# A change to a kernel

A Trainium2 kernel in Tile. Each change is traced through the code before it is run; then its result is given, and at the end why.

## The inputs

From the reference program:

~~~python
D_MODEL = 2048
BATCH = 1
SEQ = 256
DEPTH = 1
N_BRANCH = 4
BRANCH_WIDTH = D_MODEL // 4
LRU_WIDTH = BRANCH_WIDTH
LRU_BLOCKS = 8
LRU_BLOCK_DIM = LRU_WIDTH // LRU_BLOCKS
LRU_CONV = 4
LRU_C = 8.0
POOL_WIDTH = BRANCH_WIDTH
POOL_WINDOWS = (2, 4, 8, 16)
POOL_GROUPS = 4
POOL_GROUP_DIM = POOL_WIDTH // POOL_GROUPS
SCONV_WIDTH = BRANCH_WIDTH
SCONV_K = 3
ATTN_HEADS = 8
HEAD_DIM = BRANCH_WIDTH // ATTN_HEADS
ATTN_WIDTH = ATTN_HEADS * HEAD_DIM
Q_BLOCK = 128
D_FF = 4 * D_MODEL
EPS = 1e-6
IN_SIZES = (LRU_WIDTH, POOL_WIDTH, 3 * SCONV_WIDTH, 3 * ATTN_WIDTH, ATTN_HEADS, N_BRANCH * D_MODEL)
N_IN = sum(IN_SIZES)
HEAD_DIM_2 = 64
A_HEADS = 8
A_WIDTH = A_HEADS * HEAD_DIM_2
DILATED_PAIRS = ((128, 1), (512, 4), (2048, 16))
B_WIDTH = 512
CONV_WIDTH = 31
C_Q_HEADS = 16
C_KV_HEADS = 2
C_WIDTH = C_Q_HEADS * HEAD_DIM_2
C_WINDOW = 128
MIX_WIDTH = A_WIDTH + B_WIDTH + C_WIDTH
IN_WIDTH = sum(IN_WIDTHS)
D_FF_2 = -(-(8 * D_MODEL) // (3 * 256)) * 256
BLOCK = 128
def setup_inputs(seed=0):
    out = dict(first_inputs(seed))
    for name, value in second_inputs(seed + 1).items():
        if name != "x":
            out[name + "_2"] = value
    return out
def setup_inputs(seed=0):
    import zlib
    import numpy as np
    out = dict(_drawn_inputs(seed))
    spreads = {}
    factors = {'lru_br': 8.0,
     'lru_bi': 8.0,
     'q_norm_g': 4.522,
     'k_norm_g': 4.631,
     'norm1_g_2': 8.0,
     'a_q_g_2': 8.0,
     'a_k_g_2': 8.0,
     'conv_b_2': 26.001,
     'conv_ln_g_2': 45.395,
     'conv_ln_b_2': 43.936,
     'c_q_g_2': 8.0,
     'c_k_g_2': 8.0,
     'c_sinks_2': 129.716,
     'norm2_g_2': 6.291}
    for name, (base, spread) in spreads.items():
        noise = np.random.default_rng([zlib.crc32(name.encode()), seed]).standard_normal(out[name].shape)
        drawn = base * np.exp(spread * noise) if base else spread * noise
        out[name] = __import__('jax').numpy.asarray(drawn.astype(out[name].dtype))
    for name, factor in factors.items():
        out[name] = (out[name] * factor).astype(out[name].dtype)
    return out
~~~

## The kernel

This version passes the check below. Parts that the changes do not touch are left out, as marked.

~~~python
from contextlib import ExitStack
import numpy as np
import concourse.bass as bass
import concourse.tile as tile
from concourse import mybir
from concourse._compat import with_exitstack
F32 = mybir.dt.float32
F32R = mybir.dt.float32r
I32 = mybir.dt.int32
AF = mybir.ActivationFunctionType
ALU = mybir.AluOpType
AX = mybir.AxisListType
D = 2048
S = 256
FF1 = 8192
FF2 = 5632
BIG = 1.0e30
AHEAD = 120
RATE1 = 1.6
RATE2 = 1.0
RATE3 = 1.7
PEBACK = -1
LAG = 4
PACED = ('ln_gen', 'cq_gen', 'attn_head')
EPS = 1e-6
WINDOWS = (2, 4, 8, 16)
PACK = [
    ("g_mix", 16), ("g_mlp", 16), ("g_n1", 16), ("g_n2", 16),
    ("lru_cw", 16), ("lru_cb", 4), ("lru_br", 4), ("lru_bi", 4), ("lru_lam", 4),
    ("pool_scale", 4), ("sconv_w", 12), ("forget_b", 1),
    ("q_g", 1), ("k_g", 1), ("aq_g", 1), ("ak_g", 1), ("cq_g", 1), ("ck_g", 1),
    ("conv_w", 124), ("conv_b", 4), ("ln_g", 4), ("ln_b", 4), ("sinks", 16),
]
CONST = [
    ("ident", 128), ("m0", 128), ("m1", 256), ("ma0", 128), ("ma1", 256), ("mc1", 256),
    ("strip", 32), ("onehot", 8), ("gm", 6), ("cnt", 64),
]
def _offsets(spec):
    out, o = {}, 0
    for n, w in spec:
        out[n] = (o, w)
        o += w
    return out, o
PACK_AT, PACK_W = _offsets(PACK)
CONST_AT, CONST_W = _offsets(CONST)
class Side:
    def __init__(self, rate, tc, cuts):
        self.rate, self.credit, self.q = rate, 0.0, []
        self.tc, self.cuts, self.ends = tc, cuts, []
    def add(self, g):
        self.q.append(g)
        return g
    def step(self, g):
        if g.__name__ in PACED:
            with ExitStack() as st:
                st.enter_context(self.tc.issue_after(self.cuts[-1]))
                if PEBACK >= 0:
                    st.enter_context(self.tc.issue_after(self.ends[-1 - PEBACK]))
                c = next(g, None)
        else:
            c = next(g, None)
        if c is None:
            self.q.remove(g)
        return c
    def turn(self):
        self.credit = min(self.credit + self.rate, 2 * self.rate)
        for g in list(self.q):
            if self.credit <= 0:
                break
            self.credit -= self.step(g) or 0.0
    def finish(self, *gens):
        while any(g in self.q for g in gens or list(self.q)):
            for g in list(gens or self.q):
                if g in self.q:
                    self.step(g)
@with_exitstack
def two_blocks(ctx: ExitStack, tc: tile.TileContext, a: dict, out: bass.AP):
    nc = tc.nc
    act, dve, pe, pool = nc.scalar, nc.vector, nc.tensor, nc.gpsimd
    const = ctx.enter_context(tc.tile_pool(name="const", bufs=1))
    big = ctx.enter_context(tc.tile_pool(name="big", bufs=3))
    rawp = ctx.enter_context(tc.tile_pool(name="rawp", bufs=4))
    hip = ctx.enter_context(tc.tile_pool(name="hip", bufs=3))
    lop = ctx.enter_context(tc.tile_pool(name="lop", bufs=3))
    t1 = ctx.enter_context(tc.tile_pool(name="t1", bufs=4))
    tiny = ctx.enter_context(tc.tile_pool(name="tiny", bufs=4))
    mmp = ctx.enter_context(tc.tile_pool(name="mmp", bufs=2, space=bass.MemoryType.PSUM))
    auxp = ctx.enter_context(tc.tile_pool(name="auxp", bufs=2, space=bass.MemoryType.PSUM))
    res = const.tile([128, 16, S], F32, name="res")
    pack = const.tile([128, PACK_W], F32, name="pack")
    con = const.tile([128, CONST_W], F32, name="con")
    ones = const.tile([128, 128], F32, name="ones")
    rb = const.tile([128, S], F32, name="rb")
    sqacc = const.tile([128, S], F32, name="sqacc")
    rc = const.tile([128, 2, 1], F32, name="rc")
    r2 = const.tile([128, 2, 1], F32, name="r2")
    def P(name, i=0, n=None):
        o, w = PACK_AT[name]
        return pack[:, o + i:o + i + (n or 1)]
    def C(name, i=0, n=None):
        o, w = CONST_AT[name]
        return con[:, o + i:o + i + (w if n is None else n)]
    ident = C("ident")
    cuts, his = [], []
    side = Side(RATE1, tc, cuts)
    def aux(shape, name):
        return auxp.tile(shape, F32, tag="aux", name=name)
    def tmp(name="tm"):
        return t1.tile([128, S], F32, tag="tm", name=name)
    def th_tile(name="th"):
        return t1.tile([128, S], F32, tag="th", name=name, bufs=6)
    def load(src, shape, ahead=AHEAD):
        raw = rawp.tile(shape, F32, tag="raw", name="raw")
        hi = hip.tile(shape, F32R, tag="hi", name="hi")
        lo = lop.tile(shape, F32R, tag="lo", name="lo")
        with tc.high_priority(offset=ahead):
            nc.sync.dma_start(out=raw, in_=src)
            his.append(act.activation(hi, raw, AF.Copy).ins)
            cuts.append(dve.tensor_sub(lo, raw, hi).ins)
        return hi, lo
    def k_tile(ps, hi, lo, x, first, last, wide):
        if wide:
            if last:
                pe.matmul(ps[:, :S], lo, x[:, :S], start=False, stop=False)
            e = pe.matmul(ps, hi, x, start=first, stop=last)
            return e if last else pe.matmul(ps[:, :S], lo, x[:, :S], start=False, stop=False)
        else:
            pe.matmul(ps[:, :S], hi, x[:, :S], start=first, stop=False)
            pe.matmul(ps[:, :S], hi, x[:, S:], start=False, stop=False)
            return pe.matmul(ps[:, :S], lo, x[:, :S], start=False, stop=last)
    def group(w, xs, wide, k0=0, ks=None, ps=None, part=(True, True), cut=8):
        ks = list(range(16)) if ks is None else ks
        if ps is None:
            ps = mmp.tile([128, 512], F32, tag="mm", name="ps")
        for h in range(0, len(ks), cut):
            kk = ks[h:h + cut]
            n = len(kk)
            hi, lo = load(w[:, k0 + kk[0]:k0 + kk[0] + n], [128, n, 128])
            for i, k in enumerate(kk):
                e = k_tile(ps, hi[:, i], lo[:, i], xs[:, k], part[0] and h + i == 0, part[1] and h + i == len(ks) - 1, wide)
            side.ends.append(e.ins)
            side.turn()
        return ps
    def scaled(ps, r, out_ap, wide):
        if wide:
            s = tmp("s")
            act.activation(s, ps[:, S:], AF.Copy)
            dve.tensor_add(s, ps[:, :S], s)
            dve.tensor_mul(out_ap, s, r)
        else:
            dve.tensor_mul(out_ap, ps[:, :S], r)
    def split(dst, k, src):
        act.activation(dst[:, k, :S], src, AF.Copy)
        dve.tensor_sub(dst[:, k, S:], src, dst[:, k, :S])
    def split_scaled(dst, k, src, g, on_act=True):
        if on_act:
            e = act.activation(dst[:, k, :S], src, AF.Identity, scale=g)
        else:
            e = dve.tensor_scalar(dst[:, k, :S], src, g, None, op0=ALU.mult)
        f = dve.scalar_tensor_tensor(dst[:, k, S:], src, g, dst[:, k, :S], op0=ALU.mult, op1=ALU.subtract)
        return e.ins, f.ins
# ... lines 162 to 186 left out
        act.activation(e, m, AF.Exp, scale=-1.0)
# ... lines 188 to 203 left out
    def tiny_rsqrt(v, n, eng=None):
        return rsqrt(v, lambda dt: tiny.tile([128, 2, n], dt, tag="crs", name="crs", bufs=8), eng)
    def columns(ps, tiles, rhs):
        n = rhs.shape[-1]
        for i, t in enumerate(tiles):
            for h in range(2):
                pe.matmul(ps[:, h, n * i:n * i + n], t[:, 128 * h:128 * h + 128], rhs, start=True, stop=True)
    def inv_rms(sq, width, eng=None):
        ps = aux([128, 2, 1], "cps")
        columns(ps, [sq], ones[:, 0:1])
        v = tiny.tile([128, 2, 1], F32, tag="cv", name="v")
        dve.tensor_scalar(v, ps, 1.0 / width, EPS, op0=ALU.mult, op1=ALU.add)
        return tiny_rsqrt(v, 1, eng)
    def head_rms(ps, n):
        v = tiny.tile([128, 2, n], F32, tag="hv", name="hv")
        for h in range(2):
            dve.tensor_scalar(v[:, h], ps[:, h], r2[:, h], EPS, op0=ALU.mult, op1=ALU.add)
        y = tiny_rsqrt(v, n, pool)
        o = tiny.tile([128, 2, n], F32, tag="ho", name="ho")
        for h in range(2):
            pool.tensor_scalar(o[:, h], y[:, h], rc[:, h], None, op0=ALU.mult)
        return o
    def spread(c, name):
        pb = aux([128, S], name)
        for h in range(2):
            pe.matmul(pb[:, 128 * h:128 * h + 128], c[:, h].to_broadcast([128, 128]), ident, start=True, stop=True)
        return pb
    def norm(between=None):
        y = inv_rms(sqacc, D)
        dve.tensor_copy(rc, y)
        if between is not None:
            between()
        act.activation(rb, spread(y, "pb"), AF.Copy)
        dve.tensor_mul(r2, y, y)
    def square_in(r, first):
        if first:
            act.activation(sqacc, r, AF.Square)
        else:
            q = tmp("q")
            act.activation(q, r, AF.Square)
            dve.tensor_add(sqacc, sqacc, q)
    def residual(j, ps, scale, wide, g, dst, first):
        r = res[:, j]
        dve.scalar_tensor_tensor(r, ps[:, :S], scale, r, op0=ALU.mult, op1=ALU.add)
        if wide:
            dve.scalar_tensor_tensor(r, ps[:, S:], scale, r, op0=ALU.mult, op1=ALU.add)
        if g is not None:
            split_scaled(dst, j, r, g)
            square_in(r, first)
    def head_rows(tiles, pool_, got, there=None):
        n = len(tiles)
        while there is not None and len(there) < n - 2:
            yield 0.0
        ps = aux([2 * n, S], "hps")
        for j, t in enumerate(tiles):
            while there is not None and len(there) <= j:
                yield 0.0
            sq = tmp("sq")
            act.activation(sq, t, AF.Square)
            pe.matmul(ps, C("strip", 16 - 2 * j, 2 * n), sq, start=j == 0, stop=j == n - 1)
            if j % 2:
                yield 0.1
        rows = pool_.tile([2 * n, S], F32, tag=f"hrow{n}", name="hrow")
        act.activation(rows, ps, AF.Copy)
        yield 0.1
        ct = aux([128, 2, 2 * n], "ct")
        for h in range(2):
            pe.transpose(ct[:, h], rows[:, 128 * h:128 * h + 128], ident[0:2 * n, 0:2 * n])
        y = head_rms(ct, 2 * n)
        for _ in range(LAG):
            yield 0.1
        rt = aux([2 * n, S], "rt")
        for h in range(2):
            pe.transpose(rt[:, 128 * h:128 * h + 128], y[:, h], ident)
        act.activation(rows, rt, AF.Copy)
        got.append(rows)
        yield 0.1
    def head_scale(rows, j, pool_):
        ps = aux([128, S], "hsc")
        n = rows.shape[0]
        es = pool_.tile([n, 2, 64], F32, tag="es", name="es", bufs=2)
        pool.tensor_copy(es, ident[0:n, 2 * j:2 * j + 2].unsqueeze(2).to_broadcast([n, 2, 64]))
        pe.matmul(ps, es, rows, start=True, stop=True)
        return ps
    def scale_qk(qt, kt, g, rows, nq, pool_):
        for j in range(nq):
            dve.tensor_mul(qt[j], qt[j], head_scale(rows, j, pool_))
            dve.scalar_tensor_tensor(kt[j], kt[j], g, head_scale(rows, nq + j, pool_), op0=ALU.mult, op1=ALU.mult)
            yield 0.7
    def attn_head(att, h, qt, kt, v, m0, m1, dst, kd, ready, pair, scale=None, init=None, cum=None, sinks=None, pts=None, v_ok=True):
        while not ready():
            yield 0.0
        sc = scale() if scale is not None else None
        cm = cum() if cum is not None else None
        lg = auxp.tile([128, 512], F32, tag="lg", name="lg", bufs=4)
        sl = slice(64 * h, 64 * h + 64)
        seg = (slice(0, 128), slice(128, 384))
        for b in (1, 0):
            n = 128 * b + 128
            pe.matmul(lg[:, seg[b]], qt[sl, 128 * b:128 * b + 128], kt[sl, 0:n], start=True, stop=cm is None)
            if cm is not None:
                pe.matmul(lg[:, seg[b]], cm[0][:, 128 * b:128 * b + 128], cm[1][:, 0:n], start=False, stop=True)
        yield 0.2 if cm is not None else 0.0
        sp = att.tile([128, 384], F32, tag="sp", name="sp", bufs=4)
        mn = tiny.tile([128, 2], F32, tag="mn", name="mn", bufs=6)
        sm = tiny.tile([128, 2], F32, tag="sm", name="sm", bufs=6)
        for b in (1, 0):
            dve.tensor_tensor_reduce(
                sp[:, seg[b]], lg[:, seg[b]], (m0, m1)[b], 1.0 if sc is None else sc[:, b],
                3.0e38 if init is None else init, op0=ALU.add, op1=ALU.min, accum_out=mn[:, b:b + 1])
            act.activation(sp[:, seg[b]], sp[:, seg[b]], AF.Exp, bias=mn[:, b:b + 1], scale=-1.0, accum_out=sm[:, b:b + 1])
        yield 0.85
        if sinks is not None:
            dd = tiny.tile([128, 2], F32, tag="dd", name="dd")
            act.activation(dd, mn, AF.Exp, bias=sinks)
            dve.tensor_add(sm, sm, dd)
        rs = tiny.tile([128, 2], F32, tag="rcp", name="rcp", bufs=6)
        dve.reciprocal(rs, sm)
        for b in range(2):
            dve.tensor_scalar(sp[:, seg[b]], sp[:, seg[b]], rs[:, b:b + 1], None, op0=ALU.mult)
        yield 0.5
        if not pair:
            pair.append(att.tile([128, 2, 384], F32, tag="pts", name="pts", bufs=1 if cum is not None else 2) if pts is None else pts)
        pt = pair[0]
        for i in range(3):
            pe.transpose(lg[:, 128 * i:128 * i + 128], sp[:, 128 * i:128 * i + 128], ident)
        act.activation(pt[:, h], lg[:, 0:384], AF.Copy)
        pair.append(h)
        yield 0.0
        if h:
            while not v_ok or len(pair) < 3:
                yield 0.0
            o = (lg if pts is None else auxp.tile([128, 512], F32, tag="lg", name="lgo", bufs=4))[:, 0:S]
            for c0, p0, kb, st, en in ((0, 0, 0, True, True), (128, 128, 0, True, False), (128, 256, 1, False, True)):
                for i in range(2):
                    pe.matmul(o[64 * i:64 * i + 64, c0:c0 + 128], v(i, kb), pt[:, i, p0:p0 + 128], start=st, stop=en)
            split(dst, kd, o)
            yield 0.4
    def moving(w, xs, n):
        ps = [mmp.tile([128, 512], F32, tag="mm", name=f"mv{h}") for h in range(2)]
        for i in range(8):
            hi, lo = load(w[i], [128, 2, n])
            for k in range(2):
                kk = 2 * i + k
                for h in range(2):
                    xh = xs[:, kk, 128 * h:128 * h + 128]
                    xl = xs[:, kk, S + 128 * h:S + 128 * h + 128]
                    pe.matmul(ps[h][:, :n], xh, hi[:, k], start=kk == 0, stop=False)
                    pe.matmul(ps[h][:, :n], xh, lo[:, k], start=False, stop=False)
                    e = pe.matmul(ps[h][:, :n], xl, hi[:, k], start=False, stop=kk == 15)
            side.ends.append(e.ins)
            side.turn()
        return ps
    act.dma_start(out=pack, in_=a["pack"])
    warm = const.tile([128, 1], F32, name="warm")
# ... lines 359 to 361 left out
    for i in range(8):
        nc.sync.dma_start(out=res[:, 2 * i:2 * i + 2], in_=a["xT"][:, 2 * i:2 * i + 2])
        wf.append(load(a["w_0"][i], [128, 4, 128], 0))
    pool.memset(ones, 1.0)
    xs = big.tile([128, 16, 512], F32R, tag="big", name="xs")
    at = []
    for k in range(16):
        at.append(split_scaled(xs, k, res[:, k], P("g_mix", k), on_act=k % 4 != 3 and k != 0))
    ph = ExitStack()
    ph1 = ph.enter_context(tc.tile_pool(name="ph1", bufs=1))
    def p1(name, dt=F32):
        return ph1.tile([128, S], dt, tag=name, name=name)
    ab = big.tile([128, 18, S], F32, tag="big", name="ab")
    q_t = [ab[:, j] for j in range(4)]
    k_t = [ab[:, 4 + j] for j in range(4)]
    v_t = ab[:, 8:12].rearrange("p (h c) t -> p h (c t)", h=2)
    wri = ab[:, 12:16].rearrange("p a (b c) -> p (a b) c", b=2)
    wpl = ab[:, 16:18].rearrange("p a (b c) -> p (a b) c", b=2)
    ps_f, ps_q = (mmp.tile([128, 512], F32, tag="mm", name=n) for n in ("ps_f", "ps_q"))
    for k in range(16):
        hi, lo = wf[k // 2]
        for i, ps in enumerate((ps_f, ps_q)):
            e = k_tile(ps, hi[:, 2 * i + k % 2], lo[:, 2 * i + k % 2], xs[:, k], k == 0, k == 15, False)
    side.ends.append(e.ins)
    zf = p1("u")
    act.activation(zf, ps_f[:, :S], AF.Copy)
    act.activation(q_t[0], ps_q[:, :S], AF.Copy)
    nc.sync.dma_start(out=con, in_=a["con"])
    def project(j):
        act.activation(q_t[j] if j < 4 else k_t[j - 4], group(a["w_in"][20 + j], xs, False)[:, :S], AF.Copy)
    project(1)
    with tc.issue_after(his[-2]), tc.issue_after(cuts[-2]):
        for i in range(8):
            sq2 = ph1.tile([128, 2, S], F32, tag="thr", name="sq2", bufs=2)
            act.activation(sq2, res[:, 2 * i:2 * i + 2], AF.Square)
            if i == 0:
                dve.tensor_add(sqacc, sq2[:, 0], sq2[:, 1])
            else:
                dve.tensor_add(sqacc, sqacc, sq2[:, 0])
                dve.tensor_add(sqacc, sqacc, sq2[:, 1])
    project(2)
    with tc.issue_after(side.ends[-2]):
        norm(lambda: project(3))
    cums = []
    def forget_gen():
        z = zf
        dve.tensor_mul(z, z, rb)
        dve.tensor_scalar(z, z, P("forget_b"), None, op0=ALU.add)
        yield 0.6
        l1 = []
        yield from log1p_exp_neg_abs(z, lambda dt: ph1.tile([128, S], dt, tag="rs", name="lf", bufs=4), l1)
        dve.scalar_tensor_tensor(z, z, 0.0, l1[0], op0=ALU.min, op1=ALU.subtract)
        yield 0.35
        cum = p1("tt")
        dve.tensor_tensor_scan(cum, ones[:, 0:1].to_broadcast([128, S]), z, 0.0, op0=ALU.mult, op1=ALU.add)
        chi = p1("av", F32R)
        act.activation(chi, cum, AF.Copy)
        dve.tensor_sub(cum, cum, chi)
        yield 0.9
        cl, cr = p1("cl", F32R), p1("cr")
        dve.tensor_scalar(z, chi, C("gm", 0, 1), C("gm", 2, 1), op0=ALU.mult, op1=ALU.add)
        dve.scalar_tensor_tensor(cl, cum, C("gm", 1, 1), z, op0=ALU.mult, op1=ALU.add)
        dve.tensor_scalar(z, chi, C("gm", 3, 1), C("gm", 5, 1), op0=ALU.mult, op1=ALU.add)
        dve.scalar_tensor_tensor(cr, cum, C("gm", 4, 1), z, op0=ALU.mult, op1=ALU.add)
        cums.extend((cl, cr))
        yield 1.1
    gqk = tiny.tile([128, 1], F32, tag="gqk", name="gqk")
    dve.scalar_tensor_tensor(gqk, P("q_g"), -0.125, P("k_g"), op0=ALU.mult, op1=ALU.mult)
    ready, v_ok = [], []
    def qk_gen(pool_, there, ready):
        rows = []
        yield from head_rows(q_t + k_t, pool_, rows, there)
        for c in scale_qk(q_t, k_t, gqk, rows[0], 4, pool_):
            ready.append(1)
            yield c
    there = []
    side.add(forget_gen())
    side.add(qk_gen(ph1, there, ready))
    there.extend(range(4))
    for j in range(4, 8):
        project(j)
        there.append(j)
    ys = big.tile([128, 16, 512], F32R, tag="big", name="ys")
    def head1(j, h, pair):
        def cum():
            crh = ph1.tile([128, S], F32R, tag="crh", name="crh", bufs=4)
            dve.tensor_scalar(crh, cums[1], C("onehot", 2 * j + h, 1), None, op0=ALU.mult)
            return cums[0], crh
        return attn_head(ph1, h, q_t[j], k_t[j], lambda i, kb: v_t[:, kb, 128 * j + 64 * i:128 * j + 64 * i + 64],
                         C("m0"), C("m1"), ys, 12 + j, lambda: len(ready) > j and cums, pair, cum=cum, v_ok=v_ok)
    for j in range(4):
        pair = []
        for h in range(2):
            side.add(head1(j, h, pair))
    mv = moving(a["w_v"], xs, 512)
    for h in range(2):
        act.activation(v_t[:, h], mv[h], AF.Identity, scale=rc[:, h])
    v_ok.append(1)
    nc.sync.dma_start(out=wri, in_=a["lru_w"])
    nc.sync.dma_start(out=wpl, in_=a["pool_w"])
    late = ExitStack()
    late.enter_context(tc.issue_after(cuts[-1]))
    sp4 = tiny.tile([128, 4], F32, tag="sp4", name="sp4")
    l4 = []
    for _ in log1p_exp_neg_abs(P("lru_lam", 0, 4), lambda dt: tiny.tile([128, 4], dt, tag="l4", name="l4"), l4):
# ... lines 467 to 470 left out
    sp4n = tiny.tile([128, 4], F32, tag="sp4n", name="sp4n")
    dve.tensor_scalar(sp4n, sp4, -1.0, None, op0=ALU.mult)
    hbr = tiny.tile([128, 8], F32, tag="hbr", name="hbr")
    dve.tensor_scalar(hbr, P("lru_br", 0, 8), 0.5, None, op0=ALU.mult)
    late.close()
    def lru_gen(j, xa):
        u = p1("u")
        act.activation(u, xa[:, 0:S], AF.Identity, scale=P("lru_cw", j), bias=P("lru_cb", j))
        for k in range(1, 4):
            dve.scalar_tensor_tensor(u, xa[:, k:k + S], P("lru_cw", 4 * k + j), u, op0=ALU.mult, op1=ALU.add)
        yield 1.05
        pr = aux([128, 2, S], "pr")
        thr = ph1.tile([128, 2, S], F32, tag="thr", name="thr", bufs=2)
        for i in range(2):
            pe.matmul(pr[:, i], wri[:, 4 * i + j], u, start=True, stop=True)
            act.activation(thr[:, i], pr[:, i], AF.Tanh, scale=0.5, bias=hbr[:, 4 * i + j:4 * i + j + 1])
        tt = p1("tt")
        act.activation(tt, thr[:, 0], AF.Tanh, scale=sp4[:, j:j + 1], bias=sp4[:, j:j + 1])
        av = p1("av")
        act.activation(av, thr[:, 0], AF.Exp, scale=sp4n[:, j:j + 1], bias=sp4n[:, j:j + 1])
        yield 0.05
        dve.scalar_tensor_tensor(u, thr[:, 1], 1.0, u, op0=ALU.add, op1=ALU.mult)
# ... lines 493 to 495 left out
        y = rsqrt(tt, lambda dt: ph1.tile([128, S], dt, tag="rs", name="rs", bufs=4))
# ... lines 497 to 501 left out
    def pool_gen(j, xp):
        win = WINDOWS[j]
        cur, sh = xp, 1
        while sh < win:
            nx = ph1.tile([128, S + 16], F32, tag="pad2", name="nx", bufs=2)
# ... lines 507 to 521 left out
    def sconv_gen(j, zc, gb):
        cv = p1("u")
        act.activation(cv, zc[:, 0:S], AF.Identity, scale=P("sconv_w", j))
        for k in range(1, 3):
            dve.scalar_tensor_tensor(cv, zc[:, k:k + S], P("sconv_w", 4 * k + j), cv, op0=ALU.mult, op1=ALU.add)
        dve.tensor_mul(cv, cv, gb)
        yield 1.05
        split(ys, 8 + j, cv)
        yield 0.35
    seq = []
    def in_turn(n):
        for i in range(n):
            while len(seq) <= i:
                yield 0.0
            yield from seq[i]
    side.add(in_turn(12))
    for j in range(4):
        xa = ph1.tile([128, S + 3], F32, tag="pad", name="xa", bufs=3)
# ... lines 540 to 542 left out
    for j in range(4):
        zc = ph1.tile([128, S + 2], F32, tag="pad", name="zc", bufs=3)
# ... lines 545 to 553 left out
    for j in range(4):
        xp = ph1.tile([128, S + 16], F32, tag="pad", name="xp", bufs=3)
# ... lines 556 to 559 left out
    for j in range(16):
# ... lines 561 to 566 left out
        if j == 0:
            side.finish()
            ph.close()
            mg = big.tile([128, 16, 512], F32R, tag="big", name="mg")
        for hb in range(2):
            hi, lo = load(a["w_b"][j][:, 8 * hb:8 * hb + 8], [128, 8, 128])
            for i in range(2):
                n = (3, 0, 2, 1)[2 * hb + i]
                pb = auxp.tile([128, S], F32, tag="lg", name="pbr", bufs=4)
# ... lines 576 to 578 left out
                dve.scalar_tensor_tensor(g, g, 1.0, pb, op0=ALU.add, op1=ALU.mult)
                if hb or i:
                    dve.tensor_add(ths[0], ths[0], g)
        split(mg, j, ths[0])
    xs = big.tile([128, 16, 512], F32R, tag="big", name="xs1")
    for j in range(16):
        residual(j, group(a["w_out"][j], mg, True), 0.5, True, P("g_mlp", j), xs, j == 0)
    norm()
    def up1(c):
        t = big.tile([128, 16, 512], F32R, tag="big", name="a1")
        for i in range(16):
            u = tmp("uu")
            scaled(group(a["w_up"][16 * c + i], xs, True), rb, u, True)
            dve.scalar_tensor_tensor(u, u, 0.0, u, op0=ALU.max, op1=ALU.mult)
            split(t, i, u)
        return t
    def down1(c, t):
        last = c == 3
        nx = big.tile([128, 16, 512], F32R, tag="big", name="xs2") if last else None
        for j in range(16):
            residual(j, group(a["w_down"][j], t, True, k0=16 * c), 1.0, True, P("g_n1", j) if last else None, nx, j == 0)
        return nx
    ts = {0: up1(0), 1: up1(1)}
# ... lines 602 to 606 left out
    xs = down1(3, ts[3])
    norm()
    W2 = a["w_in2"]
    mix = big.tile([128, 16, 512], F32R, tag="big", name="mix")
    ph = ExitStack()
    ph2 = ph.enter_context(tc.tile_pool(name="ph2", bufs=1))
    cwh = ph2.tile([128, 124], F32, name="cwh")
    dve.tensor_scalar(cwh, P("conv_w", 0, 124), 0.5, None, op0=ALU.mult)
    lnh = ph2.tile([128, 8], F32, name="lnh")
    dve.tensor_scalar(lnh, P("ln_g", 0, 8), 0.5, None, op0=ALU.mult)
    onesw = ph2.tile([128, 128], F32, name="onesw")
    pool.memset(onesw, 1.0 / 512)
    nsk = ph2.tile([128, 16], F32, name="nsk")
    dve.tensor_scalar(nsk, P("sinks", 0, 16), -1.0, None, op0=ALU.mult)
    yb = ph2.tile([128, 4, S], F32, name="yb")
    ab = big.tile([128, 31, S], F32, tag="big", name="ab2")
    q_t = [ab[:, j] for j in range(4)]
    k_t = [ab[:, 4 + j] for j in range(4)]
    v_t = ab[:, 8:12].rearrange("p (h c) t -> p h (c t)", h=2)
    cq_t, ckp = ab[:, 12:20], ab[:, 20:22]
    ptx = ph2.tile([128, 3, S], F32, name="ptx")
    pt_t = [x.rearrange("p a t -> p (a t)").rearrange("p (h x) -> p h x", h=2)
            for x in (ab[:, 22:25], ab[:, 25:28], ab[:, 28:31], ptx)]
    side.rate = RATE2
    hps = []
    def conv_gen(j):
        while len(hps) <= j:
            yield 0.0
        hp = hps[j]
        y = yb[:, j]
        act.activation(y, hp[:, 0:S], AF.Identity, scale=cwh[:, j:j + 1], bias=P("conv_b", j))
        for k in range(1, 31):
            dve.scalar_tensor_tensor(y, hp[:, k:k + S], cwh[:, 4 * k + j:4 * k + j + 1], y, op0=ALU.mult, op1=ALU.add)
            if k % 2 == 0:
                yield 0.7
    def ln_gen():
        for j in range(4):
            yield from conv_gen(j)
        mu = aux([128, S], "mu")
        for j in range(4):
            pe.matmul(mu, onesw, yb[:, j], start=j == 0, stop=j == 3)
        yield 0.05
        va = ph2.tile([128, S], F32, name="va")
        for j in range(4):
            dve.tensor_sub(yb[:, j], yb[:, j], mu)
            if j == 0:
                act.activation(va, yb[:, j], AF.Square)
            else:
                q = tmp("vq")
                act.activation(q, yb[:, j], AF.Square)
                dve.tensor_add(va, va, q)
            yield 0.7
        lc = inv_rms(va, 512, pool)
        for _ in range(LAG):
            yield 0.1
        lb = spread(lc, "lb")
        act.activation(va, lb, AF.Copy)
        yield 0.05
        for j in range(4):
            y = yb[:, j]
            dve.tensor_mul(y, y, va)
            act.activation(y, y, AF.Identity, scale=lnh[:, j:j + 1], bias=lnh[:, 4 + j:5 + j])
            th = ph2.tile([128, S], F32, tag="lth", name="lth")
            act.activation(th, y, AF.Tanh)
            dve.scalar_tensor_tensor(y, th, 1.0, y, op0=ALU.add, op1=ALU.mult)
            split(mix, 4 + j, y)
            yield 1.05
    for j in range(4):
        hp = ph2.tile([128, S + 30], F32, tag="hp", name="hp", bufs=4)
        pool.memset(hp[:, 0:30], 0.0)
        th = th_tile("thc")
        scaled(group(W2[16 + j], xs, False), rb, th, False)
        act.activation(th, th, AF.Tanh, scale=0.5)
        bu = th_tile("bu")
        scaled(group(W2[12 + j], xs, False), rb, bu, False)
        dve.scalar_tensor_tensor(hp[:, 30:], th, 1.0, bu, op0=ALU.add, op1=ALU.mult)
        hps.append(hp)
        if j == 0:
            g_conv = side.add(ln_gen())
    gqk = tiny.tile([128, 1], F32, tag="gqk", name="gqk2")
    dve.scalar_tensor_tensor(gqk, P("aq_g"), -0.125, P("ak_g"), op0=ALU.mult, op1=ALU.mult)
    ready, v_ok = [], []
    def head_a(j, h, pair):
        return attn_head(ph2, h, q_t[j], k_t[j], lambda i, kb: v_t[:, kb, 128 * j + 64 * i:128 * j + 64 * i + 64],
                         C("ma0"), C("ma1"), mix, j, lambda: len(ready) > j, pair, pts=pt_t[j], v_ok=v_ok)
    there = []
    side.add(qk_gen(ph2, there, ready))
    for j in range(4):
        pair = []
        for h in range(2):
            side.add(head_a(j, h, pair))
    for j in range(8):
        act.activation(q_t[j] if j < 4 else k_t[j - 4], group(W2[j], xs, False)[:, :S], AF.Copy)
        there.append(j)
    side.rate = RATE3
    ckr = ph2.tile([128, S], F32, name="ckr")
    act.activation(ckr, group(W2[28], xs, False)[:, :S], AF.Copy)
    gck = tiny.tile([128, 1], F32, tag="gck", name="gck")
    dve.scalar_tensor_tensor(gck, P("cq_g"), -0.125, P("ck_g"), op0=ALU.mult, op1=ALU.mult)
    ck_ok, cq_ok, cq_sc = [], [], []
    def ck_gen():
        rows = []
        yield from head_rows([ckr], ph2, rows)
        hs = head_scale(rows[0], 0, ph2)
        dve.scalar_tensor_tensor(ckr, ckr, gck, hs, op0=ALU.mult, op1=ALU.mult)
        for g in range(2):
            for h in range(2):
                pool.dma_start(out=ckp[64 * h:64 * h + 64, g], in_=ckr[64 * g:64 * g + 64])
        ck_ok.append(1)
        yield 0.4
    side.add(ck_gen())
    cvr = th_tile("cvr")
    scaled(group(W2[29], xs, False), rb, cvr, False)
    cvt = ph2.tile([128, 2, 128], F32, name="cvt")
    ptv = aux([128, 2, 128], "ptv")
    for h in range(2):
        pe.transpose(ptv[:, h], cvr[:, 128 * h:128 * h + 128], ident)
    act.activation(cvt, ptv, AF.Copy)
    def cq_gen(j):
        while len(cq_ok) < j + 2:
            yield 0.0
        sqs = []
        for i in range(2):
            sq = tmp("sqc")
            act.activation(sq, cq_t[:, j + i], AF.Square)
            sqs.append(sq)
        yield 0.0
        ps = aux([128, 2, 4], "cqs")
        columns(ps, sqs, C("strip", 16, 2))
        o = ph2.tile([128, 2, 4], F32, tag="cqo", name="cqo", bufs=2)
        y = head_rms(ps, 4)
        for _ in range(LAG):
            yield 0.1
        pool.tensor_copy(o, y)
        cq_sc.append(o)
        yield 1.3
    def head_c(j, h, pair):
        g = j // 4
        i = 2 * (j % 2) + h
        n = 2 * j + h
        return attn_head(ph2, h, cq_t[:, j], ckp[:, g], lambda _, kb: cvt[:, kb, 64 * g:64 * g + 64],
                         C("m0"), C("mc1"), mix, 8 + j, lambda: ck_ok and len(cq_sc) > j // 2, pair,
                         scale=lambda: cq_sc[j // 2][:, :, i:i + 1], init=nsk[:, n:n + 1], sinks=P("sinks", n, 1))
    g_c = []
    for j in range(0, 8, 2):
        g_c.append(side.add(cq_gen(j)))
        for i in (j, j + 1):
            pair = []
            g_c += [side.add(head_c(i, h, pair)) for h in range(2)]
    for j in range(8):
        act.activation(cq_t[:, j], group(W2[20 + j], xs, False)[:, :S], AF.Copy)
        cq_ok.append(j)
    mv = moving(a["w_av"], xs, 512)
    for h in range(2):
        act.activation(v_t[:, h], mv[h], AF.Identity, scale=rc[:, h])
    v_ok.append(1)
    side.finish(*g_c)
    pso = [group(a["w_out2"][j], mix, False, ks=list(range(8, 16)), part=(True, False)) for j in range(2)]
    side.finish(g_conv)
    for j in range(2):
        group(a["w_out2"][j], mix, False, ks=list(range(4, 8)), ps=pso[j], part=(False, False))
    side.finish()
    ph.close()
    xs = big.tile([128, 16, 512], F32R, tag="big", name="xs3")
    for j in range(2):
        group(a["w_out2"][j], mix, False, ks=list(range(0, 4)), ps=pso[j], part=(False, True))
        residual(j, pso[j], 1.0, False, P("g_n2", j), xs, j == 0)
    for j in range(2, 16):
        residual(j, group(a["w_out2"][j], mix, True), 1.0, True, P("g_n2", j), xs, False)
    norm()
    CH = (16, 16, 12)
    OFF = (0, 16, 32)
    def up2(c):
        t = big.tile([128, 16, 512], F32R, tag="big", name="a2")
        for i in range(CH[c]):
            jj = OFF[c] + i
            g = th_tile("gg")
            scaled(group(a["w_gate2"][jj], xs, True), rb, g, True)
            th = th_tile("th2")
            act.activation(th, g, AF.Tanh, scale=0.5)
            dve.scalar_tensor_tensor(g, th, 1.0, g, op0=ALU.add, op1=ALU.mult)
            u = th_tile("u2")
            scaled(group(a["w_up2"][jj], xs, True), rb, u, True)
            dve.tensor_mul(u, u, g)
            split(t, i, u)
        return t
    def down2(c, t):
        for j in range(16):
            residual(j, group(a["w_down2"][j], t, (c, j) != (2, 15), k0=OFF[c], ks=list(range(CH[c]))), 0.5, (c, j) != (2, 15), None, None, False)
            if c == 2:
                nc.sync.dma_start(out=out[j], in_=res[:, j])
# ... lines 798 to 803 left out
def _tiles(w):
    k, n = w.shape
    return np.ascontiguousarray(w.reshape(k // 128, 128, n // 128, 128).transpose(2, 1, 0, 3))
def _moving(w):
    k, n = w.shape
    return np.ascontiguousarray(w.reshape(8, 2, 128, n).transpose(0, 2, 1, 3))
def _cols(v):
    v = np.asarray(v)
    return v.reshape(-1, v.shape[-1] // 128, 128).transpose(2, 0, 1).reshape(128, -1)
def _constants():
# ... lines 814 to 816 left out
    def put(name, v):
        o, w = CONST_AT[name]
        c[:, o:o + w] = v
    put("ident", np.eye(128))
    caus = np.where(k <= q, 0.0, BIG)
    put("m0", caus)
    put("m1", np.concatenate([np.zeros((128, 128)), caus], 1))
    def dil(d):
        n = ((d >= 0) & (d <= 128)).astype(int) + ((d >= 0) & (d % 4 == 0) & (d <= 512)) + ((d >= 0) & (d % 16 == 0) & (d <= 2048))
        return np.where(n > 0, -np.log(np.maximum(n, 1)), BIG)
# ... lines 827 to 838 left out
    put("cnt", np.tile(np.concatenate([1.0 / np.minimum(t + 1, w) for w in WINDOWS])[None], (128, 1)))
# ... lines 840 to 859 left out
    o["w_out2"] = _tiles(f["w_out_2"][0])
# ... lines 861 to 871 left out
    def put(name, v):
        s, n = PACK_AT[name]
        pk[:, s:s + n] = v
# ... lines 875 to 899 left out
def kernel(**inputs):
# ... lines 901 to 905 left out
    for name, v in _arrays(inputs).items():
        arrays[f"in_{name}_dram"] = v
        args[name] = nc.dram_tensor(f"in_{name}_dram", v.shape, F32, kind="ExternalInput").ap()
    out = nc.dram_tensor("out_0_dram", (16, 128, S), F32, kind="ExternalOutput").ap()
# ... lines 910 to 915 left out
~~~

## The check

Each version is built for the chip and then run in the instruction-level simulator with its race detector on. The run must end, and the outputs must be finite and agree with the reference within bounds. A version can fail by a data race, a semaphore race, a deadlock, NaN or inf, wrong values, a read of memory that it has not written, or a refusal by the build. The simulator fills memory that was never written with NaN and refuses most reads of bytes that still belong to an earlier tile. Tile gives a tile its slot at its first write; tiles of one tag take their slots in the order in which the code first writes them, while other ready work may be reordered; a deadlock over slots is found when the kernel is built. The race detector takes semaphore waits and drains, with what follows from them, as order. Queue order serves between TensorE's matmuls and transposes, except in the row-tile case below; on another engine it does not order a compute instruction's write after an earlier compute instruction's read, whatever the distance. It also counts as data races, when nothing orders them, two engines on one PSUM bank and 32-partition quadrant, reads included; two matmuls from different row tiles of one tiling mode into one bank and quadrant; and two Pool instructions in which different Q7 cores both read or both write the same 16 partitions, the cores being counted from each operand's start partition. A wait on an engine's compute instruction covers its earlier compute instructions. Most reads of SBUF or PSUM bytes last written under another tensor's name are refused, padding included.

## Change 1, to the kernel above

~~~diff
--- before.py
+++ after.py
@@ -16,11 +16,13 @@
 FF2 = 5632
 BIG = 1.0e30
 AHEAD = 120
-RATE1 = 1.6
-RATE2 = 1.0
-RATE3 = 1.7
-PEBACK = -1
+RATE1 = 1.5
+RATE2 = 1.9
 LAG = 4
+TAPS = 3
+ORDER = "0 k v c0 c1 1 a0 2 c2 c3 3 a1 c4 c5 c6 c7"
+FIRST = "abc"
+LIVE = 4
 PACED = ('ln_gen', 'cq_gen', 'attn_head')
 EPS = 1e-6
 WINDOWS = (2, 4, 8, 16)
@@ -46,16 +48,13 @@
 class Side:
     def __init__(self, rate, tc, cuts):
         self.rate, self.credit, self.q = rate, 0.0, []
-        self.tc, self.cuts, self.ends = tc, cuts, []
+        self.tc, self.cuts, self.ends, self.paced, self.live = tc, cuts, [], True, 0
     def add(self, g):
         self.q.append(g)
         return g
     def step(self, g):
-        if g.__name__ in PACED:
-            with ExitStack() as st:
-                st.enter_context(self.tc.issue_after(self.cuts[-1]))
-                if PEBACK >= 0:
-                    st.enter_context(self.tc.issue_after(self.ends[-1 - PEBACK]))
+        if self.paced and g.__name__ in PACED:
+            with self.tc.issue_after(self.cuts[-1]):
                 c = next(g, None)
         else:
             c = next(g, None)
@@ -70,9 +69,15 @@
             self.credit -= self.step(g) or 0.0
     def finish(self, *gens):
         while any(g in self.q for g in gens or list(self.q)):
-            for g in list(gens or self.q):
-                if g in self.q:
-                    self.step(g)
+            live = self.live
+            todo = [g for g in gens or self.q if g in self.q]
+            at = [g.gi_frame.f_lasti for g in todo]
+            for g in todo:
+                self.step(g)
+            if live == self.live and at == [g.gi_frame and g.gi_frame.f_lasti for g in todo]:
+                for g in list(self.q):
+                    if g not in todo:
+                        self.step(g)
 @with_exitstack
 def two_blocks(ctx: ExitStack, tc: tile.TileContext, a: dict, out: bass.AP):
     nc = tc.nc
@@ -291,11 +296,15 @@
             dve.scalar_tensor_tensor(kt[j], kt[j], g, head_scale(rows, nq + j, pool_), op0=ALU.mult, op1=ALU.mult)
             yield 0.7
     def attn_head(att, h, qt, kt, v, m0, m1, dst, kd, ready, pair, scale=None, init=None, cum=None, sinks=None, pts=None, v_ok=True):
-        while not ready():
+        while not ready() or side.live >= LIVE:
             yield 0.0
+        side.live += 1
         sc = scale() if scale is not None else None
         cm = cum() if cum is not None else None
         lg = auxp.tile([128, 512], F32, tag="lg", name="lg", bufs=4)
+        sp = att.tile([128, 384], F32, tag="sp", name="sp", bufs=4)
+        mn = tiny.tile([128, 2], F32, tag="mn", name="mn", bufs=6)
+        sm = tiny.tile([128, 2], F32, tag="sm", name="sm", bufs=6)
         sl = slice(64 * h, 64 * h + 64)
         seg = (slice(0, 128), slice(128, 384))
         for b in (1, 0):
@@ -304,9 +313,6 @@
             if cm is not None:
                 pe.matmul(lg[:, seg[b]], cm[0][:, 128 * b:128 * b + 128], cm[1][:, 0:n], start=False, stop=True)
         yield 0.2 if cm is not None else 0.0
-        sp = att.tile([128, 384], F32, tag="sp", name="sp", bufs=4)
-        mn = tiny.tile([128, 2], F32, tag="mn", name="mn", bufs=6)
-        sm = tiny.tile([128, 2], F32, tag="sm", name="sm", bufs=6)
         for b in (1, 0):
             dve.tensor_tensor_reduce(
                 sp[:, seg[b]], lg[:, seg[b]], (m0, m1)[b], 1.0 if sc is None else sc[:, b],
@@ -329,15 +335,19 @@
             pe.transpose(lg[:, 128 * i:128 * i + 128], sp[:, 128 * i:128 * i + 128], ident)
         act.activation(pt[:, h], lg[:, 0:384], AF.Copy)
         pair.append(h)
+        if h == 0 or pts is not None:
+            side.live -= 1
         yield 0.0
         if h:
-            while not v_ok or len(pair) < 3:
+            while not v_ok or len(pair) < 3 or (pts is not None and side.live >= LIVE):
                 yield 0.0
             o = (lg if pts is None else auxp.tile([128, 512], F32, tag="lg", name="lgo", bufs=4))[:, 0:S]
             for c0, p0, kb, st, en in ((0, 0, 0, True, True), (128, 128, 0, True, False), (128, 256, 1, False, True)):
                 for i in range(2):
                     pe.matmul(o[64 * i:64 * i + 64, c0:c0 + 128], v(i, kb), pt[:, i, p0:p0 + 128], start=st, stop=en)
             split(dst, kd, o)
+            if pts is None:
+                side.live -= 1
             yield 0.4
     def moving(w, xs, n):
         ps = [mmp.tile([128, 512], F32, tag="mm", name=f"mv{h}") for h in range(2)]
@@ -428,15 +438,17 @@
     gqk = tiny.tile([128, 1], F32, tag="gqk", name="gqk")
     dve.scalar_tensor_tensor(gqk, P("q_g"), -0.125, P("k_g"), op0=ALU.mult, op1=ALU.mult)
     ready, v_ok = [], []
-    def qk_gen(pool_, there, ready):
+    def qk_gen(pool_, qt, kt, there, ready, after=0):
+        while len(ready) < after:
+            yield 0.0
         rows = []
-        yield from head_rows(q_t + k_t, pool_, rows, there)
-        for c in scale_qk(q_t, k_t, gqk, rows[0], 4, pool_):
+        yield from head_rows(qt + kt, pool_, rows, there)
+        for c in scale_qk(qt, kt, gqk, rows[0], len(qt), pool_):
             ready.append(1)
             yield c
     there = []
     side.add(forget_gen())
-    side.add(qk_gen(ph1, there, ready))
+    side.add(qk_gen(ph1, q_t, k_t, there, ready))
     there.extend(range(4))
     for j in range(4, 8):
         project(j)
@@ -637,8 +649,8 @@
         act.activation(y, hp[:, 0:S], AF.Identity, scale=cwh[:, j:j + 1], bias=P("conv_b", j))
         for k in range(1, 31):
             dve.scalar_tensor_tensor(y, hp[:, k:k + S], cwh[:, 4 * k + j:4 * k + j + 1], y, op0=ALU.mult, op1=ALU.add)
-            if k % 2 == 0:
-                yield 0.7
+            if k % TAPS == 0 or k == 30:
+                yield 0.4 * TAPS
     def ln_gen():
         for j in range(4):
             yield from conv_gen(j)
@@ -671,7 +683,7 @@
             dve.scalar_tensor_tensor(y, th, 1.0, y, op0=ALU.add, op1=ALU.mult)
             split(mix, 4 + j, y)
             yield 1.05
-    for j in range(4):
+    def conv_in(j):
         hp = ph2.tile([128, S + 30], F32, tag="hp", name="hp", bufs=4)
         pool.memset(hp[:, 0:30], 0.0)
         th = th_tile("thc")
@@ -681,29 +693,17 @@
         scaled(group(W2[12 + j], xs, False), rb, bu, False)
         dve.scalar_tensor_tensor(hp[:, 30:], th, 1.0, bu, op0=ALU.add, op1=ALU.mult)
         hps.append(hp)
-        if j == 0:
-            g_conv = side.add(ln_gen())
     gqk = tiny.tile([128, 1], F32, tag="gqk", name="gqk2")
     dve.scalar_tensor_tensor(gqk, P("aq_g"), -0.125, P("ak_g"), op0=ALU.mult, op1=ALU.mult)
-    ready, v_ok = [], []
+    gck = tiny.tile([128, 1], F32, tag="gck", name="gck")
+    dve.scalar_tensor_tensor(gck, P("cq_g"), -0.125, P("ck_g"), op0=ALU.mult, op1=ALU.mult)
+    ckr = ph2.tile([128, S], F32, name="ckr")
+    cvt = ph2.tile([128, 2, 128], F32, name="cvt")
+    ready, v_ok, cv_ok = [], [], []
+    ck_ok, cq_ok, cq_sc = [], [], []
     def head_a(j, h, pair):
         return attn_head(ph2, h, q_t[j], k_t[j], lambda i, kb: v_t[:, kb, 128 * j + 64 * i:128 * j + 64 * i + 64],
                          C("ma0"), C("ma1"), mix, j, lambda: len(ready) > j, pair, pts=pt_t[j], v_ok=v_ok)
-    there = []
-    side.add(qk_gen(ph2, there, ready))
-    for j in range(4):
-        pair = []
-        for h in range(2):
-            side.add(head_a(j, h, pair))
-    for j in range(8):
-        act.activation(q_t[j] if j < 4 else k_t[j - 4], group(W2[j], xs, False)[:, :S], AF.Copy)
-        there.append(j)
-    side.rate = RATE3
-    ckr = ph2.tile([128, S], F32, name="ckr")
-    act.activation(ckr, group(W2[28], xs, False)[:, :S], AF.Copy)
-    gck = tiny.tile([128, 1], F32, tag="gck", name="gck")
-    dve.scalar_tensor_tensor(gck, P("cq_g"), -0.125, P("ck_g"), op0=ALU.mult, op1=ALU.mult)
-    ck_ok, cq_ok, cq_sc = [], [], []
     def ck_gen():
         rows = []
         yield from head_rows([ckr], ph2, rows)
@@ -714,14 +714,6 @@
                 pool.dma_start(out=ckp[64 * h:64 * h + 64, g], in_=ckr[64 * g:64 * g + 64])
         ck_ok.append(1)
         yield 0.4
-    side.add(ck_gen())
-    cvr = th_tile("cvr")
-    scaled(group(W2[29], xs, False), rb, cvr, False)
-    cvt = ph2.tile([128, 2, 128], F32, name="cvt")
-    ptv = aux([128, 2, 128], "ptv")
-    for h in range(2):
-        pe.transpose(ptv[:, h], cvr[:, 128 * h:128 * h + 128], ident)
-    act.activation(cvt, ptv, AF.Copy)
     def cq_gen(j):
         while len(cq_ok) < j + 2:
             yield 0.0
@@ -746,31 +738,71 @@
         n = 2 * j + h
         return attn_head(ph2, h, cq_t[:, j], ckp[:, g], lambda _, kb: cvt[:, kb, 64 * g:64 * g + 64],
                          C("m0"), C("mc1"), mix, 8 + j, lambda: ck_ok and len(cq_sc) > j // 2, pair,
-                         scale=lambda: cq_sc[j // 2][:, :, i:i + 1], init=nsk[:, n:n + 1], sinks=P("sinks", n, 1))
+                         v_ok=cv_ok, scale=lambda: cq_sc[j // 2][:, :, i:i + 1], init=nsk[:, n:n + 1], sinks=P("sinks", n, 1))
     g_c = []
-    for j in range(0, 8, 2):
-        g_c.append(side.add(cq_gen(j)))
+    def conv_part(j):
+        if j == 0:
+            g_conv.append(side.add(ln_gen()))
+        conv_in(j)
+    def c_part(j):
+        if j % 2 == 0:
+            g_c.append(side.add(cq_gen(j)))
+            for i in (j, j + 1):
+                pair = []
+                g_c.extend(side.add(head_c(i, h, pair)) for h in range(2))
+        act.activation(cq_t[:, j], group(W2[20 + j], xs, False)[:, :S], AF.Copy)
+        cq_ok.append(j)
+    def a_part(n):
+        j, there = 2 * n, []
+        g_a.append(side.add(qk_gen(ph2, q_t[j:j + 2], k_t[j:j + 2], there, ready, j)))
         for i in (j, j + 1):
             pair = []
-            g_c += [side.add(head_c(i, h, pair)) for h in range(2)]
-    for j in range(8):
-        act.activation(cq_t[:, j], group(W2[20 + j], xs, False)[:, :S], AF.Copy)
-        cq_ok.append(j)
+            for h in range(2):
+                g_a.append(side.add(head_a(i, h, pair)))
+        for i in (j, j + 1, j + 4, j + 5):
+            act.activation(q_t[i] if i < 4 else k_t[i - 4], group(W2[i], xs, False)[:, :S], AF.Copy)
+            there.append(i)
+    def k_part():
+        act.activation(ckr, group(W2[28], xs, False)[:, :S], AF.Copy)
+        side.add(ck_gen())
+    def v_part():
+        cvr = th_tile("cvr")
+        scaled(group(W2[29], xs, False), rb, cvr, False)
+        ptv = aux([128, 2, 128], "ptv")
+        for h in range(2):
+            pe.transpose(ptv[:, h], cvr[:, 128 * h:128 * h + 128], ident)
+        act.activation(cvt, ptv, AF.Copy)
+        cv_ok.append(1)
+    g_conv, g_a = [], []
+    for o in ORDER.split():
+        if o == "k":
+            k_part()
+        elif o == "v":
+            v_part()
+        elif o[0] == "c":
+            c_part(int(o[1:]))
+        elif o[0] == "a":
+            a_part(int(o[1:]))
+        else:
+            conv_part(int(o))
     mv = moving(a["w_av"], xs, 512)
     for h in range(2):
         act.activation(v_t[:, h], mv[h], AF.Identity, scale=rc[:, h])
     v_ok.append(1)
-    side.finish(*g_c)
-    pso = [group(a["w_out2"][j], mix, False, ks=list(range(8, 16)), part=(True, False)) for j in range(2)]
-    side.finish(g_conv)
-    for j in range(2):
-        group(a["w_out2"][j], mix, False, ks=list(range(4, 8)), ps=pso[j], part=(False, False))
-    side.finish()
-    ph.close()
-    xs = big.tile([128, 16, 512], F32R, tag="big", name="xs3")
-    for j in range(2):
-        group(a["w_out2"][j], mix, False, ks=list(range(0, 4)), ps=pso[j], part=(False, True))
-        residual(j, pso[j], 1.0, False, P("g_n2", j), xs, j == 0)
+    side.paced = False
+    pso = []
+    for n, part in enumerate(FIRST):
+        side.finish(*{"a": g_a, "b": g_conv, "c": g_c}[part])
+        ks = {"a": range(4), "b": range(4, 8), "c": range(8, 16)}[part]
+        if n == 2:
+            ph.close()
+            xs = big.tile([128, 16, 512], F32R, tag="big", name="xs3")
+        for j in range(2):
+            ps = group(a["w_out2"][j], mix, False, ks=list(ks), ps=pso[j] if n else None, part=(n == 0, n == 2))
+            if n == 0:
+                pso.append(ps)
+            if n == 2:
+                residual(j, ps, 1.0, False, P("g_n2", j), xs, j == 0)
     for j in range(2, 16):
         residual(j, group(a["w_out2"][j], mix, True), 1.0, True, P("g_n2", j), xs, False)
     norm()
~~~

### Trace

1. The diff in order.
- Constants: `RATE1` 1.5, `RATE2` 1.9, new `TAPS`, `ORDER`, `FIRST`, `LIVE`; `RATE3` and `PEBACK` go.
- `Side`: `paced`, `live`; `step` loses the PE edge; `finish` gains a fallback.
- `attn_head`: gate on `side.live`; `sp`, `mn`, `sm` tile() calls move up; tag `lg` has 4 PSUM slots.
- `qk_gen`: takes `qt`, `kt`, `after`; phase 2 uses 4 tiles and tag `hrow4`.
- `conv_gen`: yields every 3 taps.
- Phase 2: parts functions, `ckr`, `cvt`, `gck` allocated earlier, `cv_ok`, new projection order.
- Tail: `pso` groups run over mix 0-3, 4-7, 8-15; `ph.close()` moves into n == 2.

2. Names. `PEBACK` is read only in the removed `step` lines, `RATE3` only in a removed line. `side` is made before any head runs. `g_conv, g_a = [], []` stands before the `ORDER` loop, so the closures find them. `gqk` is read late by `qk_gen`; in phase 2 it is already the `gqk2` tile, in phase 1 the first one. `g_c.extend(... for h in range(2))` is consumed at once, so `i` and `pair` have the right values.

3. `finish`. Can `g.gi_frame.f_lasti` meet a None frame? `todo` holds only generators in `self.q`, and `step` removes one when it ends. After a round, `g.gi_frame and ...` covers ended ones. A generator inside `yield from` keeps its outer `f_lasti` and may look stuck; then the others are stepped too, which only advances valid work. With `finish(*g_a)`, an a head that is held by `side.live >= LIVE` sees c heads advanced by the fallback. No Python loop runs for ever there.

4. `live` balance. Phase 1 (`pts is None`): h=0 subtracts after its copy, h=1 after `split`. Phase 2 a heads subtract at the copy for both h; the `if pts is None` line does not repeat it. c heads act as in phase 1. Each head adds one and subtracts one, so the count returns to 0.

5. Can four h=1 heads fill the count while their h=0 heads stay outside? The two stand next to each other in the queue with the same `ready`, and nothing runs between their visits, so h=0 enters first. Phase 1 before `v_ok`: j0h1 and j1h1 stay, j2h0 and j2h1 enter; j2h0 leaves, j3h0 enters and leaves, j3h1 enters. Four wait, and `v_ok.append(1)` follows from `moving`, which uses `mm` only.

6. Phase 1 has `pts` with one slot. The j1h0 copy waits for pair 0's matmuls, while the count has already dropped. Physically `lg` can hold j0h1, j1h0, j1h1 and one later head. Pair 0's output goes to j0h1's own `lg` and needs only `v_t` and `pts` 0, so it frees both and the chain moves. There is no cycle.

7. Tag `lg` in phase 2: an a h=1 head takes `lgo` without adding to `live`, under `side.live >= LIVE` false: 3 at most plus 1 makes 4, and its `split` comes in the same step. `sp` is held by at most 4 heads; `mn` and `sm` have 6 slots. The moved `tile()` calls take no slot, since a slot is given at first write, and that is still the `tensor_tensor_reduce` or `Exp`.

8. c pairs use `pts` with 2 slots and `cqo` with 2. Third `cqo` (j=4) waits for the four heads of c0 and c1. Could later c4 heads take all `lg` slots before those? c0 and c1 heads are earliest in the queue and become ready once `ck_ok` and `cq_sc[0]` exist, before the a0 heads; the c4 ones come after a1. With at most 4 in flight the early four enter first. A credit break could shift one entry, yet each turn restarts at the front. The risk is small, and smaller than with ungated heads.

9. `head_rows` with n = 4: `ps` is [8, 256]; `C("strip", 16 - 2 * j, 8)` spans columns 16..23 at j=0, 14..21 at j=1, 10..17 at j=3. The pair at strip columns 16 and 17 then lands in rows 0-1, 2-3, 6-7, as in the form with width 16 and width 2. `there` gets q j, q j+1, k j, k j+1, the same order as `qt + kt`. The wait `len(there) < n - 2` starts at 2. `head_scale` takes ident rows 0..7, columns 2j, and for keys 2(2+j), up to 7. `ident[0:8, 0:8]` fits the transpose.

10. Second `qk_gen`: `after` = 2 waits for both ready marks of a0, so `ready` indices 2 and 3 belong to heads 2 and 3. Its `rows` in `hrow4` (one slot) is first written after a0's last `head_scale` read was traced. Bytes per partition equal those of `hrow8`, 1 KiB, so space does not grow.

11. Tag `aux`, 2 slots. Held over yields: `hps` of one qk generator and `mu` of `ln_gen`. A third, `cqs`, may wait. Does either holder need `cqs`? `hps` waits for projections (mm, loads), `mu` for DVE subtractions after an earlier cut. Neither needs it. The main stream's `ptv` comes at "v", when only conv 0 exists, so `mu` and a0's `hps` are not open. Its bank is free to come.

12. Pacing edges point to `cuts[-1]`, traced before the paced instruction. A cut waits for load slots freed by main groups whose evacuations in phase 2 go to `ab2`, `ckr` or `th`, none held by heads. In the tail `mix` reads do depend on heads, and `side.paced = False` is set before the first such group, so later conv and c work carries no edge behind those loads.

13. Writers before readers. `ckr` is written in `k_part` before `ck_gen` is added. `cvt` is written before `cv_ok.append(1)`, and c heads pass `v_ok=cv_ok`. Pair c j needs `cq_ok` of length j+2. `ckp` is written by the Pool DMAs before `ck_ok`. `v_t` comes before `v_ok`. `cq_sc` grows in order, since the earlier `cq_gen` stands ahead in the queue.

14. `TAPS`: yields at 3, 6, ..., 30; taps 1..30 all run, and `hps` receives conv 0..3 in order.

15. Tail. Part a finishes `g_a`, reading mix 0-3; b reads 4-7; c reads 8-15. `part` is (True, False), (False, False), (False, True), so one start on the first k=0 matmul of each `pso` bank and one stop. The Trainium skill's page on PSUM states that a `first_mm` clears a bank's bits; no other start touches these two `mm` banks meanwhile, since side work uses `aux` and `lg`. Both `mm` slots are held and no group needs a third. After n == 2, `g_a`, `g_conv`, `g_c` are ended; `ck_gen` may have only its return left, touching no tile after `ph.close()`. `xs3` takes the slot of xs2, whose last reader is `moving`.

16. PSUM engine conflicts: each `lg`, `aux` and `mm` tile has its own bank, and within one tile Tile serializes same-bank accesses of two engines. Moved calls add no new pair.

17. Weighing: no certain fault. The riskiest place is slot pressure on `lg` with `pts` and `cqo`; the line `while not ready() or side.live >= LIVE` keeps at most four heads open, with h=0 before h=1. The left-out parts of `lru_gen` and `pool_gen` are not judged. The forecast is a pass, with a slot deadlock as the main remainder.

Verdict before the run: it passes the check (chance of passing: 84 in 100).

### Result

The version passed the check.

## Why change 1 passed

A near version deadlocked:

~~~text
DeadlockException: Deadlock detected!
Tile es_17490 (needed by I-17491, InstTensorCopy from kernel.py::286) is waiting for a slot of tag 'es' (without tag= or offset=, a tile's tag is its name) of pool 'ph2' (bufs=2); all of that tag's slots are held by es_17474, es_17479.
Tile hrow_17247 (needed by I-17248, InstActivation from kernel.py::268) is waiting for a slot of tag 'hrow4' of pool 'ph2' (bufs=1); all of that tag's slots are held by hrow_16881.
[cut]
~~~

From that version to this one (the hunks that bear on the fault; 9 others are left out):

~~~diff
--- before.py
+++ after.py
@@ -17,10 +17,11 @@
 BIG = 1.0e30
 AHEAD = 120
-RATE1 = 1.6
-RATE3 = 1.5
-PEBACK = -1
+RATE1 = 1.5
+RATE2 = 1.9
 LAG = 4
-TAPS = 2
-ORDER = "0 k v c0 c1 c2 c3 1 c4 c5 c6 c7 2 a0 3 a1"
+TAPS = 3
+ORDER = "0 k v c0 c1 1 a0 2 c2 c3 3 a1 c4 c5 c6 c7"
+FIRST = "abc"
+LIVE = 4
 PACED = ('ln_gen', 'cq_gen', 'attn_head')
 EPS = 1e-6
@@ -430,5 +439,7 @@
     dve.scalar_tensor_tensor(gqk, P("q_g"), -0.125, P("k_g"), op0=ALU.mult, op1=ALU.mult)
     ready, v_ok = [], []
-    def qk_gen(pool_, qt, kt, there, ready):
+    def qk_gen(pool_, qt, kt, there, ready, after=0):
+        while len(ready) < after:
+            yield 0.0
         rows = []
         yield from head_rows(qt + kt, pool_, rows, there)
@@ -744,9 +755,9 @@
     def a_part(n):
         j, there = 2 * n, []
-        side.add(qk_gen(ph2, q_t[j:j + 2], k_t[j:j + 2], there, ready))
+        g_a.append(side.add(qk_gen(ph2, q_t[j:j + 2], k_t[j:j + 2], there, ready, j)))
         for i in (j, j + 1):
             pair = []
             for h in range(2):
-                side.add(head_a(i, h, pair))
+                g_a.append(side.add(head_a(i, h, pair)))
         for i in (j, j + 1, j + 4, j + 5):
             act.activation(q_t[i] if i < 4 else k_t[i - 4], group(W2[i], xs, False)[:, :S], AF.Copy)
~~~

The easiest break is the single `hrow4` slot that both phase 2 `qk_gen` generators share. `a_part` runs twice, and each generator writes its own `rows` with `act.activation(rows, ps, AF.Copy)`.

In the near version, `qk_gen` had no gate. The second generator could trace that write before the first had finished `scale_qk`, with `head_scale` reads of the first `rows` untraced. Tile first writes tiles of one tag in code order, and a slot is released only after all its readers.

The message fits: `hrow_17247` waits for a slot held by `hrow_16881`, and an `es` copy waits behind `es_17474` and `es_17479`. Likely those two `es` tiles await `head_scale` matmuls that also need a PSUM `aux` slot. One of the two `aux` slots is likely held by the second generator's `hps`, which only the blocked copy into `hrow` frees. The message is cut, so the last link is not shown.

Here `while len(ready) < after` with `after` = 2 holds the second generator. `ready.append(1)` follows each traced q/k scaling, so both marks mean that all four `head_scale` reads of the first `rows`, its last readers, are already traced. The slot rule comes from the check's stated rules and the message. `ORDER` and `LIVE` changed too; the effect of the gate alone is not run.

On a chip. No chip run of this version is shown, and a pass in the simulator leaves that open.

The trace in hindsight. The forecast was right. Step 10 decided it: it quotes `after` = 2 and notes that `hrow4` has one slot, first written by the second generator only after the last `head_scale` read was traced. Step 11 closes the PSUM side by counting `hps` of one generator and `mu` against two `aux` slots, a count that holds because of that gate. The closing weighing put the main risk on `lg`, `pts` and `cqo`, whereas the near run broke on `hrow4` and `es`. The pass settles the open doubt in step 8 about `cqo` order for this version. Step 15's slot for `xs3` is a guess about Tile's choice. Nothing rested on left-out lines.

To carry over. When a change runs two generators that share a one-slot tag, check that the second's first write is traced only after the first's last read, or that the first's remaining reads need nothing that the second holds or blocks, such as PSUM slots.
